# Value projection regrouped to four heads per weight chunk, with weight staging, pipeline buffers and scratch space re-budgeted

A Trainium2 kernel in Tile, reviewed for correctness before it was run.

## The reference

~~~python
import math
import jax, jax.numpy as jnp
from jax import lax
import numpy as np
D_MODEL = 1024
BATCH = 1
SEQ = 512
DEPTH = 2
EXPAND = 2
BRANCH = EXPAND * D_MODEL
N_HEADS = 16
QK_HALF = 64
V_DIM = 2 * QK_HALF
QK_WIDTH = N_HEADS * 2 * QK_HALF
N_MIXERS = 2
CHUNK = 128
SGU_GROUPS = 16
SGU_GROUP_DIM = BRANCH // SGU_GROUPS
N_BUCKETS = 32
MAX_DISTANCE = 128
Q_BLOCK = 128
EPS = 1e-6
N_ATTN = (DEPTH + 1) // 2
N_SGU = DEPTH // 2
kernel_name = "hybrid_diffattn_chunked_sgu"
def rms_norm(x, g):
    xf = x.astype(jnp.float32)
    y = xf * lax.rsqrt(jnp.mean(xf * xf, axis=-1, keepdims=True) + EPS)
    return (y * g.astype(jnp.float32)).astype(x.dtype)
def t5_bucket(rel):
    n = jnp.maximum(-rel, 0)
    max_exact = N_BUCKETS // 2
    nf = jnp.maximum(n, 1).astype(jnp.float32)
    large = max_exact + (jnp.log(nf / max_exact) / math.log(MAX_DISTANCE / max_exact)
                         * (N_BUCKETS - max_exact)).astype(jnp.int32)
    large = jnp.minimum(large, N_BUCKETS - 1)
    return jnp.where(n < max_exact, n, large)
def diff_attention_branch(h, w_in, lq1, lk1, lq2, lk2, subln_g, rel_bias, lam_init):
    B, S, _ = h.shape
    proj = h @ w_in
    q = proj[..., :QK_WIDTH].reshape(B, S, N_HEADS, 2, QK_HALF)
    k = proj[..., QK_WIDTH:2 * QK_WIDTH].reshape(B, S, N_HEADS, 2, QK_HALF)
    v = proj[..., 2 * QK_WIDTH:2 * QK_WIDTH + BRANCH].reshape(B, S, N_HEADS, V_DIM)
    gate = proj[..., 2 * QK_WIDTH + BRANCH:]
    lam = (jnp.exp(jnp.sum(lq1.astype(jnp.float32) * lk1.astype(jnp.float32)))
           - jnp.exp(jnp.sum(lq2.astype(jnp.float32) * lk2.astype(jnp.float32))) + lam_init)
    q = q.transpose(3, 0, 2, 1, 4)
    k = k.transpose(3, 0, 2, 1, 4)
    v = v.transpose(0, 2, 1, 3)
    k1, k2 = k[0], k[1]
    nb = S // Q_BLOCK
    qb = q.reshape(2, B, N_HEADS, nb, Q_BLOCK, QK_HALF).transpose(3, 0, 1, 2, 4, 5)
    k_pos = jnp.arange(S, dtype=jnp.int32)
    scale = QK_HALF ** -0.5
    table = rel_bias.astype(jnp.float32)
    def block(args):
        i, q_i = args
        q_pos = i * Q_BLOCK + jnp.arange(Q_BLOCK, dtype=jnp.int32)
        rel = k_pos[None, :] - q_pos[:, None]
        bias = table[t5_bucket(rel)].transpose(2, 0, 1)
        causal = rel <= 0
        def probs(qq, kk):
            s = jnp.einsum('bhqd,bhkd->bhqk', qq, kk).astype(jnp.float32) * scale + bias
            s = jnp.where(causal, s, -jnp.inf)
            return jax.nn.softmax(s, axis=-1)
        a = probs(q_i[0], k1) - lam * probs(q_i[1], k2)
        return jnp.einsum('bhqk,bhkd->bhqd', a.astype(v.dtype), v)
    o = lax.map(block, (jnp.arange(nb, dtype=jnp.int32), qb))
    o = o.transpose(1, 0, 3, 2, 4).reshape(B, S, N_HEADS, V_DIM)
    o = rms_norm(o, subln_g) * (1.0 - lam_init)
    o = o.reshape(B, S, BRANCH)
    return o * jax.nn.silu(gate)
def spatial_gating_branch(h, w_in, v_gain, w_s, b_s):
    B, S, _ = h.shape
    proj = h @ w_in
    u = proj[..., :BRANCH]
    v = rms_norm(proj[..., BRANCH:2 * BRANCH], v_gain)
    gate = proj[..., 2 * BRANCH:]
    v = v.reshape(B, S // CHUNK, CHUNK, SGU_GROUPS, SGU_GROUP_DIM)
    causal = jnp.tril(jnp.ones((CHUNK, CHUNK), dtype=bool))
    w = jnp.where(causal[None], w_s, jnp.zeros((), w_s.dtype))
    y = jnp.einsum('gts,bcsgd->bctgd', w, v) + b_s.T[:, :, None]
    y = y.reshape(B, S, BRANCH)
    return u * y * jax.nn.silu(gate)
def setup_inputs(seed: int = 0) -> dict:
    key = jax.random.key(seed)
    ks = jax.random.split(key, 17)
    f32 = jnp.float32
    n = lambda k, shape, s: jax.random.normal(k, shape, f32) * s
    return {
        "x": n(ks[0], (BATCH, SEQ, D_MODEL), 1.0),
        "rel_bias": n(ks[1], (N_BUCKETS, N_HEADS), 0.5),
        "attn_norm": 1.0 + n(ks[2], (N_ATTN, D_MODEL), 0.02),
        "attn_w_in": n(ks[3], (N_ATTN, D_MODEL, 2 * QK_WIDTH + 2 * BRANCH), D_MODEL ** -0.5),
        "attn_lam_q1": n(ks[4], (N_ATTN, QK_HALF), 0.1),
        "attn_lam_k1": n(ks[5], (N_ATTN, QK_HALF), 0.1),
        "attn_lam_q2": n(ks[6], (N_ATTN, QK_HALF), 0.1),
        "attn_lam_k2": n(ks[7], (N_ATTN, QK_HALF), 0.1),
        "attn_subln": 1.0 + n(ks[8], (N_ATTN, V_DIM), 0.02),
        "attn_w_out": n(ks[9], (N_ATTN, BRANCH, D_MODEL), BRANCH ** -0.5),
        "sgu_norm": 1.0 + n(ks[10], (N_SGU, D_MODEL), 0.02),
        "sgu_w_in": n(ks[11], (N_SGU, D_MODEL, 3 * BRANCH), D_MODEL ** -0.5),
        "sgu_v_norm": 1.0 + n(ks[12], (N_SGU, BRANCH), 0.02),
        "sgu_w_s": n(ks[13], (N_SGU, SGU_GROUPS, CHUNK, CHUNK), CHUNK ** -0.5),
        "sgu_b_s": 1.0 + n(ks[14], (N_SGU, SGU_GROUPS, CHUNK), 0.02),
        "sgu_w_out": n(ks[15], (N_SGU, BRANCH, D_MODEL), BRANCH ** -0.5),
        "final_norm": 1.0 + n(ks[16], (D_MODEL,), 0.02),
    }
def reference(x, rel_bias, attn_norm, attn_w_in, attn_lam_q1, attn_lam_k1, attn_lam_q2,
              attn_lam_k2, attn_subln, attn_w_out, sgu_norm, sgu_w_in, sgu_v_norm, sgu_w_s,
              sgu_b_s, sgu_w_out, final_norm):
    for i in range(DEPTH):
        j = i // N_MIXERS
        if i % N_MIXERS == 0:
            lam_init = 0.8 - 0.6 * math.exp(-0.3 * i)
            h = rms_norm(x, attn_norm[j])
            y = diff_attention_branch(h, attn_w_in[j], attn_lam_q1[j], attn_lam_k1[j],
                                      attn_lam_q2[j], attn_lam_k2[j], attn_subln[j],
                                      rel_bias, lam_init)
            x = x + y @ attn_w_out[j]
        else:
            h = rms_norm(x, sgu_norm[j])
            y = spatial_gating_branch(h, sgu_w_in[j], sgu_v_norm[j], sgu_w_s[j], sgu_b_s[j])
            x = x + y @ sgu_w_out[j]
    return rms_norm(x, final_norm)
_drawn_inputs = setup_inputs
def setup_inputs(seed=0):
    import zlib
    import numpy as np
    out = dict(_drawn_inputs(seed))
    spreads = {}
    factors = {'attn_lam_k1': 3.421,
     'attn_lam_q2': 3.625,
     'attn_subln': 5.257,
     'sgu_norm': 3.438,
     'sgu_v_norm': 8.0,
     'sgu_b_s': 6.214,
     'final_norm': 2.856}
    for name, (base, spread) in spreads.items():
        noise = np.random.default_rng([zlib.crc32(name.encode()), seed]).standard_normal(out[name].shape)
        drawn = base * np.exp(spread * noise) if base else spread * noise
        out[name] = __import__('jax').numpy.asarray(drawn.astype(out[name].dtype))
    for name, factor in factors.items():
        out[name] = (out[name] * factor).astype(out[name].dtype)
    return out
~~~

## The kernel before

This version passed the check below.

~~~python
import math
from contextlib import ExitStack
import numpy as np
import concourse.bass as bass
import concourse.tile as tile
from concourse import mybir
from concourse.masks import make_identity
F32 = mybir.dt.float32
F32R = mybir.dt.float32r
I32 = mybir.dt.int32
AF = mybir.ActivationFunctionType
ALU = mybir.AluOpType
P = 128
D = 1024
S = 512
BR = 2048
NH = 16
HALF = 64
NB = S // P
KD = D // P
KB = BR // P
NBUCK = 32
MAXD = 128
EPS = 1e-6
LAM_INIT = 0.8 - 0.6 * math.exp(0.0)
NEG = -3.0e38
TLEN = 640
def bucket_onehot():
    n = (S - 1) - np.arange(TLEN)
    nn = np.maximum(n, 0)
    half = NBUCK // 2
    nf = np.maximum(nn, 1).astype(np.float32)
    large = half + (
        np.log(nf / np.float32(half)) / np.float32(math.log(MAXD / half)) * np.float32(NBUCK - half)
    ).astype(np.int32)
    large = np.minimum(large, NBUCK - 1)
    b = np.where(nn < half, nn, large)
    b = np.where(n < 0, NBUCK, b)
    oh = np.zeros((NBUCK + 1, TLEN), np.float32)
    oh[b, np.arange(TLEN)] = 1.0
    return oh
def build(ctx, tc, x, rel_bias, attn_norm, w_in, lq1, lk1, lq2, lk2, subln, w_out,
          sgu_norm, sgu_w_in, sgu_v_norm, sgu_w_s, sgu_b_s, sgu_w_out, final_norm, onehot, out):
    nc = tc.nc
    def pool(name, bufs, **kw):
        return ctx.enter_context(tc.tile_pool(name=name, bufs=bufs, **kw))
    const = pool("const", 1)
    wraw = pool("wraw", 2)
    wsp = pool("wsp", 2)
    act = pool("act", 1)
    small = pool("small", 3)
    psum = pool("psum", 8, space=bass.MemoryType.PSUM)
    dram = pool("dram", 1, space=bass.MemoryType.DRAM)
    def bank(name):
        return psum.tile([P, S], F32, tag="ps", name=name)
    def in_src(w, n0):
        return w[0, :, n0:n0 + 2 * P].rearrange("(k p) n -> p k n", p=P), [KD, 2 * P]
    def wide_src(w, c, n0):
        return w[0, c * S:(c + 1) * S, n0:n0 + S].rearrange("(k p) n -> p k n", p=P), [4, S]
    chunks = []
    for p in range(NH // 2):
        for base in (2 * BR, 0, BR):
            chunks.append(in_src(w_in, base + p * 2 * P))
        if p == 0:
            for c in range(NH // 2):
                chunks.append(in_src(w_in, 3 * BR + c * 2 * P))
    for m in range(2):
        for c in range(4):
            chunks.append(wide_src(w_out, c, m * S))
    for c in range(2 * BR // S):
        chunks.append(wide_src(sgu_w_in, c % 2, BR + c // 2 * S))
    for c in range(NH // 2):
        for base in (2 * BR, 0):
            chunks.append(in_src(sgu_w_in, base + c * 2 * P))
    for m in range(2):
        for c in range(4):
            chunks.append(wide_src(sgu_w_out, c, m * S))
    raws, splits = {}, {}
    PIECES = 4
    def load(i):
        if i < len(chunks) and i not in raws:
            src, shape = chunks[i]
            raws[i] = wraw.tile([P] + shape, F32, tag="raw", name="raw")
            n = shape[0] // (2 if i == 0 else 1)
            for k in range(0, shape[0], n):
                nc.sync.dma_start(raws[i][:, k:k + n], src[:, k:k + n])
    def split(i, piece):
        if i >= len(chunks):
            return
        load(i)
        shape = chunks[i][1]
        if i not in splits:
            splits[i] = [wsp.tile([P] + shape, F32R, tag=t, name=t) for t in ("hi", "lo")] + [0]
        hi, lo, done = splits[i]
        if piece < done:
            return
        splits[i][2] = piece + 1
        n = shape[0] // PIECES
        sl = slice(piece * n, (piece + 1) * n)
        nc.scalar.copy(hi[:, sl], raws[i][:, sl])
        eng = nc.gpsimd if i < 2 else nc.vector
        eng.tensor_tensor(lo[:, sl], raws[i][:, sl], hi[:, sl].bitcast(F32), ALU.subtract)
    class Chunk:
        def __init__(self, i, n):
            for p in range(PIECES):
                split(i, p)
            load(i + 1)
            load(i + 2)
            self.i, self.n, self.t = i, n, 0
            self.hi, self.lo = splits[i][0], splits[i][1]
        def tick(self):
            self.t += 1
            for p in range(PIECES):
                if self.t >= self.n * (p + 1) // (PIECES + 1):
                    split(self.i + 1, p)
    xr = const.tile([P, NB, D], F32, name="xr")
    gb = const.tile([P, D], F32, name="gb")
    xv = x[0].rearrange("(b p) d -> p b d", p=P)
    nc.sync.dma_start(xr[:, 0, :], xv[:, 0, :])
    nc.sync.dma_start(gb, attn_norm.broadcast_to([P, D]))
    nc.sync.dma_start(xr[:, 1, :], xv[:, 1, :])
    load(0)
    for b in range(2, NB):
        nc.sync.dma_start(xr[:, b, :], xv[:, b, :])
    ident = const.tile([P, P], F32, name="ident")
    make_identity(nc, ident)
    flip = const.tile([P, P], F32, name="flip")
    nc.vector.tensor_copy(flip, ident[:, ::-1])
    MAGIC = 1597463007.0 - 2.0 ** 22 - 2.0 ** 30
    def newton(dst, v, n):
        y = small.tile([P, n], F32, name=f"ry{n}")
        u = small.tile([P, n], F32, name=f"ru{n}")
        nc.vector.tensor_scalar(y.bitcast(I32), v.bitcast(I32), -0.5, MAGIC, ALU.mult, ALU.add)
        for it in range(3):
            if n == 1:
                nc.vector.scalar_tensor_tensor(u, y, v, y, ALU.mult, ALU.mult)
            else:
                nc.vector.tensor_tensor(u, y, v, ALU.mult)
                nc.vector.tensor_tensor(u, u, y, ALU.mult)
            nc.vector.scalar_tensor_tensor(dst if it == 2 else y, u, 1.5, y, ALU.add, ALU.mult)
    def rsqrt(dst, ssum, n, scale):
        v = small.tile([P, n], F32, name=f"rv{n}")
        nc.vector.tensor_scalar(v, ssum, -0.5 * scale, -0.5 * EPS, ALU.mult, ALU.add)
        newton(dst, v, n)
    hT = [act.tile([P, KD, S], F32R, name=f"hT{i}") for i in range(2)]
    yT = act.tile([P, KB, S], F32, name="yT")
    junk = act.tile([P, S], F32, name="junk")
    sq = [[const.tile([P, 2], F32, name=f"sq{r}_{b}") for b in range(NB)] for r in range(3)]
    hv = [{}, {}, {}]
    def square(r, b, m=None):
        sl = slice(0, D) if m is None else slice(m * S, (m + 1) * S)
        c = 0 if m is None else m
        drop = yT[:, KB - 2:KB, :].rearrange("p k n -> p (k n)") if m is None else junk
        nc.scalar.activation(drop, xr[:, b, sl], AF.Square, accum_out=sq[r][b][:, c:c + 1])
        if c == 0:
            hv[r][b] = const.tile([P, 1], F32, name=f"hv{r}_{b}")
    def row_scale(r, b, halves):
        rs = small.tile([P, 1], F32, name="rs")
        if halves:
            nc.vector.scalar_tensor_tensor(hv[r][b], sq[r][b][:, 1:2], -0.5 / D, hv[r][b], ALU.mult, ALU.add)
        else:
            half_mean(r, b)
        newton(rs, hv[r][b], 1)
        return rs
    def half_mean(r, b):
        nc.vector.tensor_scalar(hv[r][b], sq[r][b][:, 0:1], -0.5 / D, -0.5 * EPS, ALU.mult, ALU.add)
    hi_last, hT_last, xs_last = [None], [None], [None]
    def norm_rows(r, b):
        rs = row_scale(r, b, r > 0)
        xs = small.tile([P, D], F32, name="xs", bufs=2)
        for m in range(2):
            ms = slice(m * S, (m + 1) * S)
            xs_last[0] = nc.vector.scalar_tensor_tensor(xs[:, ms], xr[:, b, ms], rs, gb[:, ms], ALU.mult, ALU.mult)
        sl = slice(b * P, (b + 1) * P)
        for q in range(KD // 4):
            pt = bank("ptx")
            for j in range(4):
                k = 4 * q + j
                nc.tensor.transpose(pt[:, j * P:(j + 1) * P], xs[:, k * P:(k + 1) * P], ident)
            pq = pt.rearrange("p (j n) -> p j n", n=P)
            hi_last[0] = nc.scalar.copy(hT[0][:, 4 * q:4 * q + 4, sl], pq)
            hT_last[0] = nc.vector.tensor_tensor(hT[1][:, 4 * q:4 * q + 4, sl], pq, hT[0][:, 4 * q:4 * q + 4, sl].bitcast(F32),
                                    ALU.subtract)
    def proj_t(ps, w, c):
        cs = slice(c * P, (c + 1) * P)
        for k in range(KD):
            nc.tensor.matmul(ps, lhsT=w.hi[:, k, cs], rhs=hT[0][:, k, :], start=(k == 0), stop=False)
            nc.tensor.matmul(ps, lhsT=w.hi[:, k, cs], rhs=hT[1][:, k, :], start=False, stop=False)
            nc.tensor.matmul(ps, lhsT=w.lo[:, k, cs], rhs=hT[0][:, k, :], start=False, stop=(k == KD - 1))
            w.tick()
            yield
    def proj_n(ps, w, b, lo_last=False):
        bs = slice(b * P, (b + 1) * P)
        terms = ((0, w.hi), (0, w.lo), (1, w.hi))
        if lo_last:
            order = [(k, t) for t in (0, 2) for k in range(KD)] + [(k, 1) for k in range(KD)]
        else:
            order = [(k, t) for k in range(KD) for t in range(3)]
        n = len(order)
        for i, (k, t) in enumerate(order):
            a, m = terms[t]
            nc.tensor.matmul(ps, lhsT=hT[a][:, k, bs], rhs=m[:, k, :], start=(i == 0), stop=(i == n - 1))
            if i % 6 == 5:
                w.tick()
                yield
    def out_half(i0, m, store, cs=range(4), acc=None, finish=None):
        for c in cs:
            w = Chunk(i0 + c, 16)
            yh, yl = store(c)
            for i in range(4):
                k = 4 * c + i
                nc.scalar.copy(yh[:, i], yT[:, k, :])
                nc.vector.tensor_tensor(yl[:, i], yT[:, k, :], yh[:, i].bitcast(F32), ALU.subtract)
            for b in range(NB):
                bs = slice(b * P, (b + 1) * P)
                for j in range(4):
                    k = 4 * c + j
                    nc.tensor.matmul(acc[b], lhsT=yh[:, j, bs], rhs=w.hi[:, j, :], start=(k == 0), stop=False)
                    nc.tensor.matmul(acc[b], lhsT=yh[:, j, bs], rhs=w.lo[:, j, :], start=False, stop=False)
                    nc.tensor.matmul(acc[b], lhsT=yl[:, j, bs], rhs=w.hi[:, j, :], start=False, stop=(k == KB - 1))
                    w.tick()
                    yield
                if c == 3:
                    finish(b)
    def run(g):
        for _ in g:
            pass
    def hT_store(c):
        o = 4 * (c % 2)
        return hT[0][:, o:o + 4, :], hT[1][:, o:o + 4, :]
    def residual(r, m, acc):
        def finish(b):
            ms = slice(m * S, (m + 1) * S)
            add = nc.vector.tensor_tensor(xr[:, b, ms], acc[b], xr[:, b, ms], ALU.add)
            square(r, b, m)
            if m == 0:
                half_mean(r, b)
            return add
        return finish
    scope = tc.tile_pool(name="att", bufs=2)
    att = scope.__enter__()
    QKV = {}
    def prepare(r, b):
        for bb in ([0, 1] if b == 0 else [b + 1]):
            if bb < NB:
                square(r, bb)
        norm_rows(r, b)
    def project_pair(p, norm=None):
        i0 = 3 * p + (NH // 2 if p else 0)
        if norm is not None:
            prepare(norm, 0)
            with tc.issue_after(xs_last[0].ins):
                for piece in range(PIECES):
                    split(i0, piece)
        w = Chunk(i0, 16)
        v = att.tile([P, NB, 2 * P], F32, name="v")
        for bb in range(2):
            ps = bank("psv")
            for i in range(2):
                b = 2 * bb + i
                for u, _ in enumerate(proj_n(ps[:, i * 2 * P:(i + 1) * 2 * P], w, b, norm is not None and b == 0)):
                    yield
                    if norm is not None and u == 1 and b + 1 < NB:
                        prepare(norm, b + 1)
            nc.scalar.copy(v[:, 2 * bb:2 * bb + 2, :], ps.rearrange("p (b n) -> p b n", b=2))
        qk = []
        for which in range(2):
            w = Chunk(i0 + 1 + which, 16)
            for j in range(2):
                ps = bank("psqk")
                yield from proj_t(ps, w, j)
                th = att.tile([P, NB, P], F32R, tag="qkh", name="qkh", bufs=6)
                tl = att.tile([P, NB, P], F32R, tag="qkl", name="qkl", bufs=6)
                sc = HALF ** -0.5 if which == 0 else 1.0
                pr = ps.rearrange("p (b n) -> p b n", b=NB)
                if which == 0:
                    pr = pr[:, :, ::-1]
                nc.scalar.activation(th, pr, AF.Copy, scale=sc)
                nc.vector.scalar_tensor_tensor(tl, pr, sc, th.bitcast(F32), ALU.mult, ALU.subtract)
                qk.append((th, tl))
        QKV[p] = qk, v
    run(project_pair(0, 0))
    late = ExitStack()
    for last in (hi_last[0], hT_last[0]):
        late.enter_context(tc.issue_after(last.ins))
    setup = tc.tile_pool(name="setup", bufs=1)
    stp = setup.__enter__()
    lt = stp.tile([P, 4, HALF], F32, name="lt")
    for i, t in enumerate((lq1, lk1, lq2, lk2)):
        nc.scalar.dma_start(lt[:, i, :], t.broadcast_to([P, HALF]))
    lj = stp.tile([P, HALF], F32, name="lj")
    ls = const.tile([P, 2], F32, name="ls")
    for i in range(2):
        nc.vector.tensor_tensor_reduce(out=lj, in0=lt[:, 2 * i, :], in1=lt[:, 2 * i + 1, :], scale=1.0,
                                       scalar=0.0, op0=ALU.mult, op1=ALU.add, accum_out=ls[:, i:i + 1])
    le = const.tile([P, 2], F32, name="le")
    neglam = const.tile([P, 1], F32, name="neglam")
    NV = KB + 1
    vecs = stp.tile([NV, P], F32, name="vecs")
    nc.scalar.dma_start(vecs[0:KB], sgu_v_norm.rearrange("o (k p) -> (o k) p", p=P))
    nc.scalar.dma_start(vecs[KB:NV], subln)
    pv = bank("pv")
    nc.tensor.transpose(pv[:, 0:NV], vecs, ident[0:NV, 0:NV])
    cols = const.tile([P, NV], F32, name="cols")
    nc.vector.tensor_copy(cols, pv[:, 0:NV])
    gv = cols[:, 0:KB]
    gsub = const.tile([P, 1], F32, name="gsub")
    nc.vector.tensor_scalar(gsub, cols[:, KB:NV], 1.0 - LAM_INIT, None, ALU.mult)
    tabx = stp.tile([NBUCK + 1, NH], F32, name="tabx")
    nc.vector.memset(tabx[NBUCK:NBUCK + 1], NEG)
    nc.scalar.dma_start(tabx[0:NBUCK], rel_bias)
    oh = yT[0:NBUCK + 1, 0:2, :].rearrange("p k n -> p (k n)")[:, 0:TLEN]
    nc.scalar.dma_start(oh, onehot)
    tb = dram.tile([NH, TLEN], F32, name="tb")
    for c in range(2):
        pt = bank("pt")
        sl = slice(c * (TLEN // 2), (c + 1) * (TLEN // 2))
        nc.tensor.matmul(pt[0:NH, 0:TLEN // 2], lhsT=tabx, rhs=oh[:, sl], start=True, stop=True)
        tbs = stp.tile([NH, TLEN // 2], F32, name="tbs")
        nc.vector.tensor_copy(tbs, pt[0:NH, 0:TLEN // 2])
        nc.scalar.dma_start(tb[:, sl], tbs)
    setup.__exit__(None, None, None)
    late.close()
    for c in range(NH // 2):
        w = Chunk(3 + c, 16)
        for j in range(2):
            ps = bank("psg")
            run(proj_t(ps, w, j))
            nc.scalar.activation(yT[:, 2 * c + j, :], ps, AF.Silu)
    nc.scalar.activation(le, ls, AF.Exp)
    nc.vector.tensor_tensor(neglam, le[:, 1:2], le[:, 0:1], ALU.subtract)
    nc.vector.tensor_scalar(neglam, neglam, -LAM_INIT, None, ALU.add)
    class Head:
        def __init__(self, h):
            self.h = h
            qk, self.v = QKV[h // 2]
            self.q, self.k = qk[h % 2], qk[2 + h % 2]
            self.bias = self.po = None
            self.left = NB
        def need_bias(self):
            if self.bias is None:
                self.bias = att.tile([P, S], F32, name="bias")
                nc.gpsimd.dma_start(self.bias, bass.AP(tensor=tb.tensor, offset=tb.offset + self.h * TLEN,
                                                       ap=[[1, P], [1, S]]))
        def normalise(self):
            ssq = small.tile([P, NB], F32, name="ssq")
            self.on = att.tile([P, NB, P], F32, name="on")
            for ii in range(NB):
                nc.scalar.activation(self.on[:, ii, :], self.po[:, ii * P:(ii + 1) * P], AF.Square,
                                     accum_out=ssq[:, ii:ii + 1])
            rs = small.tile([P, NB], F32, name="rso")
            rsqrt(rs, ssq, NB, 1.0 / P)
            nc.vector.tensor_tensor(self.on, self.po.rearrange("p (b n) -> p b n", b=NB),
                                    rs.unsqueeze(2).broadcast_to([P, NB, P]), ALU.mult)
        def close(self):
            pt = bank("pto")
            for i in range(NB):
                nc.tensor.transpose(pt[:, i * P:(i + 1) * P], self.on[:, i, :], flip)
            nc.vector.scalar_tensor_tensor(yT[:, self.h, :], pt, gsub, yT[:, self.h, :], ALU.mult, ALU.mult)
    class Group:
        def __init__(self, *parts):
            self.parts, col = [], 0
            for hd, i in parts:
                n = (i + 1) * P
                self.parts.append((hd, i, slice(col, col + n)))
                col += n
            self.width = col
        def scores(self):
            m = len(self.parts)
            ps = [bank("pss") for _ in range(2)]
            for hd, i, cs in self.parts:
                hd.need_bias()
                for t, (a, c) in enumerate(((0, 0), (0, 1), (1, 0))):
                    for f in range(2):
                        fs = slice(f * HALF, (f + 1) * HALF)
                        nc.tensor.matmul(ps[f][:, cs], lhsT=hd.q[a][fs, i],
                                         rhs=hd.k[c][fs, 0:i + 1].rearrange("p b n -> p (b n)"),
                                         start=(t == 0), stop=(t == 2))
            self.e = e = [att.tile([P, S], F32, name=f"e{f}", bufs=3 - f) for f in range(2)]
            nm = small.tile([P, 4], F32, name="nm")
            l = small.tile([P, 4], F32, name="l")
            for j, (hd, i, cs) in enumerate(self.parts):
                n = (i + 1) * P
                for f in range(2):
                    col = slice(2 * j + f, 2 * j + f + 1)
                    nc.vector.tensor_tensor_reduce(out=e[f][:, cs], in0=ps[f][:, cs], in1=hd.bias[:, S - n:S],
                                                   scale=-1.0, scalar=-NEG, op0=ALU.add, op1=ALU.min,
                                                   accum_out=nm[:, col])
                    nc.scalar.activation(e[f][:, cs], e[f][:, cs], AF.Exp, scale=-1.0, bias=nm[:, col],
                                         accum_out=l[:, col])
            r = small.tile([P, 4], F32, name="r")
            r2 = small.tile([P, 2], F32, name="r2")
            nc.vector.reciprocal(r[:, 0:2 * m], l[:, 0:2 * m])
            nc.vector.tensor_scalar(r2[:, 0:m], r[:, 1:2 * m:2], neglam, None, ALU.mult)
            for j, (hd, i, cs) in enumerate(self.parts):
                nc.vector.tensor_scalar(e[0][:, cs], e[0][:, cs], r[:, 2 * j:2 * j + 1], None, ALU.mult)
                nc.vector.scalar_tensor_tensor(e[0][:, cs], e[1][:, cs], r2[:, j:j + 1], e[0][:, cs],
                                               ALU.mult, ALU.add)
        def flip(self):
            pa = bank("pa")
            for c in range(0, self.width, P):
                nc.tensor.transpose(pa[:, c:c + P], self.e[0][:, c:c + P], ident)
            self.at = att.tile([P, S], F32, name="at", bufs=3)
            nc.scalar.copy(self.at[:, 0:self.width], pa[:, 0:self.width])
        def values(self):
            for hd, i, cs in self.parts:
                if hd.po is None:
                    hd.po = bank("po")
                j = hd.h % 2
                for b in range(i + 1):
                    c = cs.start + b * P
                    nc.tensor.matmul(hd.po[:, i * P:(i + 1) * P], lhsT=self.at[:, c:c + P],
                                     rhs=hd.v[:, b, j * P:(j + 1) * P], start=(b == 0), stop=(b == i))
                hd.left -= 1
                if hd.left == 0:
                    hd.normalise()
    def attention_steps(heads):
        one, two = heads
        groups = [Group((one, 3)), Group((one, 2), (one, 0)), Group((one, 1), (two, 1)), Group((two, 3)),
                  Group((two, 2), (two, 0))]
        slots = [[] for _ in range(len(groups) + 5)]
        for t, g in enumerate(groups):
            slots[t].append((2, g.scores))
            slots[t + 2].append((0, g.flip))
            slots[t + 3].append((1, g.values))
        slots[7].append((3, one.close))
        slots[9].append((3, two.close))
        return [[f for _, f in sorted(sl, key=lambda z: z[0])] for sl in slots]
    def interleave(slots, filler, units):
        n = len(slots)
        done = 0
        for t, sl in enumerate(slots):
            for f in sl:
                f()
            want = units * (t + 1) // n
            while done < want:
                if next(filler, StopIteration) is StopIteration:
                    break
                done += 1
        run(filler)
    for p in range(1, NH // 2):
        interleave(attention_steps([Head(2 * p - 2), Head(2 * p - 1)]), project_pair(p), 48)
    i0 = NH // 2 + 3 * (NH // 2)
    acc = [bank(f"acc{b}") for b in range(NB)]
    interleave(attention_steps([Head(NH - 2), Head(NH - 1)]), out_half(i0, 0, hT_store, range(3), acc), 48)
    scope.__exit__(None, None, None)
    run(out_half(i0, 0, hT_store, [3], acc, residual(1, 0, acc)))
    yps = tc.tile_pool(name="yp", bufs=2)
    yp = yps.__enter__()
    def yp_store(c):
        return [yp.tile([P, 4, S], F32R, tag=t, name=t) for t in ("yh", "yl")]
    acc = [bank(f"acc{b}") for b in range(NB)]
    nc.scalar.dma_start(gb, sgu_norm.broadcast_to([P, D]))
    run(out_half(i0 + 4, 1, yp_store, range(4), acc, residual(1, 1, acc)))
    yps.__exit__(None, None, None)
    scope = tc.tile_pool(name="sgu", bufs=2)
    sp = scope.__enter__()
    wsn = yT[:, 0:4, :].rearrange("p k (g s) -> p (k g) s", s=P)
    nc.gpsimd.dma_start(wsn, sgu_w_s[0].rearrange("g t s -> t g s"))
    nc.gpsimd.affine_select(wsn, wsn, pattern=[[0, KB], [-1, P]], compare_op=ALU.is_ge, fill=0.0, base=0,
                            channel_multiplier=1)
    bs_bc = sp.tile([P, KB * P], F32, name="bs_bc", bufs=1)
    nc.gpsimd.dma_start(bs_bc, sgu_b_s.rearrange("o g t -> o (g t)").broadcast_to([P, KB * P]))
    wst = sp.tile([P, KB, P], F32, name="wst", bufs=1)
    i0 += 8
    vn = sp.tile([P, NB, BR], F32, name="vn", bufs=1)
    vss = const.tile([P, NB, BR // S], F32, name="vss")
    acc = {}
    norm_rows(1, 0)
    for c in range(2 * BR // S):
        w = Chunk(i0 + c, 16)
        for b in range(NB):
            bs = slice(b * P, (b + 1) * P)
            if c % 2 == 0:
                acc[b] = bank("vacc")
            for j in range(4):
                k = 4 * (c % 2) + j
                nc.tensor.matmul(acc[b], lhsT=hT[0][:, k, bs], rhs=w.hi[:, j, :], start=(k == 0), stop=False)
                nc.tensor.matmul(acc[b], lhsT=hT[0][:, k, bs], rhs=w.lo[:, j, :], start=False, stop=False)
                nc.tensor.matmul(acc[b], lhsT=hT[1][:, k, bs], rhs=w.hi[:, j, :], start=False, stop=(k == KD - 1))
                w.tick()
                if c == 0 and j == 1 and b + 1 < NB:
                    norm_rows(1, b + 1)
            if c % 2:
                nc.scalar.activation(junk, acc[b], AF.Square, accum_out=vss[:, b, c // 2:c // 2 + 1])
                nc.vector.tensor_copy(vn[:, b, c // 2 * S:(c // 2 + 1) * S], acc[b])
        if 3 <= c < 3 + KB // 4:
            q = c - 3
            pt = bank("ptw")
            for j in range(4):
                nc.tensor.transpose(pt[:, j * P:(j + 1) * P], wsn[:, 4 * q + j, :], ident)
            nc.vector.tensor_copy(wst[:, 4 * q:4 * q + 4, :], pt.rearrange("p (g t) -> p g t", t=P))
    vs = small.tile([P, NB], F32, name="vs")
    vrs = const.tile([P, NB], F32, name="vrs")
    nc.vector.tensor_reduce(vs, vss, mybir.AxisListType.X, ALU.add)
    rsqrt(vrs, vs, NB, 1.0 / BR)
    for b in range(NB):
        nc.vector.tensor_scalar(vn[:, b, :], vn[:, b, :], vrs[:, b:b + 1], None, ALU.mult)
    i0 += 8
    for c in range(KB // 2):
        w = Chunk(i0 + 2 * c, 16)
        sg = []
        for j in range(2):
            ps = bank("psgt")
            run(proj_t(ps, w, j))
            sg.append(sp.tile([P, S], F32, name="sg", bufs=3))
            nc.scalar.activation(sg[j], ps, AF.Silu)
        w = Chunk(i0 + 2 * c + 1, 16)
        for j in range(2):
            g = 2 * c + j
            py = bank("psy")
            for b in range(NB):
                nc.tensor.matmul(py[:, b * P:(b + 1) * P], lhsT=vn[:, b, g * P:(g + 1) * P], rhs=wst[:, g, :],
                                 start=True, stop=True)
            yb = sp.tile([P, NB, P], F32, name="yb")
            bb = bs_bc[:, g * P:(g + 1) * P].unsqueeze(1).broadcast_to([P, NB, P])
            nc.vector.scalar_tensor_tensor(yb, py.rearrange("p (b t) -> p b t", b=NB), gv[:, g:g + 1], bb,
                                           ALU.mult, ALU.add)
            ybf = yb.rearrange("p b t -> p (b t)")
            nc.vector.tensor_tensor(ybf, ybf, sg[j], ALU.mult)
            ps = bank("psu")
            run(proj_t(ps, w, j))
            nc.vector.tensor_tensor(yT[:, g, :], ps, ybf, ALU.mult)
    i0 += 16
    scope.__exit__(None, None, None)
    yps = tc.tile_pool(name="yp2", bufs=2)
    yp = yps.__enter__()
    fin = yp.tile([P, D], F32, name="fin", bufs=1)
    nc.scalar.dma_start(fin, final_norm.rearrange("(o d) -> o d", o=1).broadcast_to([P, D]))
    acc = [bank(f"acc{b}") for b in range(NB)]
    run(out_half(i0, 0, hT_store, range(4), acc, residual(2, 0, acc)))
    for b in range(NB):
        nc.vector.tensor_tensor(xr[:, b, 0:S], xr[:, b, 0:S], fin[:, 0:S], ALU.mult)
    ov = out[0].rearrange("(b p) d -> p b d", p=P)
    acc = [bank(f"acc{b}") for b in range(NB)]
    last = residual(2, 1, acc)
    def emit(b):
        rs = row_scale(2, b, True)
        nc.scalar.activation(xr[:, b, 0:S], xr[:, b, 0:S], AF.Copy, scale=rs)
        nc.vector.scalar_tensor_tensor(xr[:, b, S:D], xr[:, b, S:D], rs, fin[:, S:D], ALU.mult, ALU.mult)
        for m in range(2):
            nc.sync.dma_start(ov[:, b, m * S:(m + 1) * S], xr[:, b, m * S:(m + 1) * S])
    def finish(b):
        add = last(b)
        if b < NB - 2:
            emit(b)
        elif b == NB - 1:
            emit(b - 1)
            with tc.issue_after(add.ins):
                emit(b)
    run(out_half(i0 + 4, 1, yp_store, range(4), acc, finish))
    yps.__exit__(None, None, None)
_INS = ["x", "rel_bias", "attn_norm", "attn_w_in", "attn_lam_q1", "attn_lam_k1", "attn_lam_q2", "attn_lam_k2",
        "attn_subln", "attn_w_out", "sgu_norm", "sgu_w_in", "sgu_v_norm", "sgu_w_s", "sgu_b_s", "sgu_w_out",
        "final_norm"]
def kernel(**inputs):
    import concourse.bacc as bacc
    from concourse.bass_utils import run_bass_kernel_spmd
    nc = bacc.Bacc("TRN2", target_bir_lowering=False, num_devices=1)
    arrays, args = {}, []
    named = [(n, np.ascontiguousarray(inputs[n])) for n in _INS] + [("onehot", bucket_onehot())]
    for name, a in named:
        arrays[f"in_{name}"] = a
        args.append(nc.dram_tensor(f"in_{name}", a.shape, mybir.dt.from_np(a.dtype), kind="ExternalInput").ap())
    args.append(nc.dram_tensor("out_y", (1, S, D), F32, kind="ExternalOutput").ap())
    with tile.TileContext(nc) as tc, ExitStack() as ctx:
        build(ctx, tc, *args)
    r = run_bass_kernel_spmd(nc, [arrays], core_ids=[0])
    return r.results[0]["out_y"]
~~~

## The change

The change projects V for four heads at a time from two wide 512-column chunks, so that each value matmul streams a full PSUM bank, and it spreads the projection of one group over two attention passes. Raw weights are staged as half-chunk tiles in three slots, and split weights get three slots, so two value chunks can stay live while the next chunk is split. SBUF is recovered by keeping the norm gain, the scaled rows and the setup scratch in idle rows of `yT`, and by trimming `on` and `at`. The gain is broadcast with a one-row matmul, and the last Q/K projection now flows into the first output-projection units over the final two attention passes.

~~~diff
--- before.py
+++ after.py
@@ -44,10 +44,10 @@
     nc = tc.nc
     def pool(name, bufs, **kw):
         return ctx.enter_context(tc.tile_pool(name=name, bufs=bufs, **kw))
     const = pool("const", 1)
-    wraw = pool("wraw", 2)
-    wsp = pool("wsp", 2)
+    wraw = pool("wraw", 3)
+    wsp = pool("wsp", 3)
     act = pool("act", 1)
     small = pool("small", 3)
     psum = pool("psum", 8, space=bass.MemoryType.PSUM)
     dram = pool("dram", 1, space=bass.MemoryType.DRAM)
@@ -57,14 +57,25 @@
         return w[0, :, n0:n0 + 2 * P].rearrange("(k p) n -> p k n", p=P), [KD, 2 * P]
     def wide_src(w, c, n0):
         return w[0, c * S:(c + 1) * S, n0:n0 + S].rearrange("(k p) n -> p k n", p=P), [4, S]
     chunks = []
-    for p in range(NH // 2):
-        for base in (2 * BR, 0, BR):
-            chunks.append(in_src(w_in, base + p * 2 * P))
-        if p == 0:
-            for c in range(NH // 2):
-                chunks.append(in_src(w_in, 3 * BR + c * 2 * P))
+    def add_values(g):
+        first = len(chunks)
+        chunks.extend(wide_src(w_in, c, 2 * BR + g * S) for c in range(2))
+        return first
+    def add_pair(p):
+        first = len(chunks)
+        chunks.extend(in_src(w_in, base + p * 2 * P) for base in (0, BR))
+        return first
+    v_at, qk_at = {0: add_values(0)}, {0: add_pair(0)}
+    gate_at = len(chunks)
+    for c in range(NH // 2):
+        chunks.append(in_src(w_in, 3 * BR + c * 2 * P))
+    for p in range(1, NH // 2):
+        qk_at[p] = add_pair(p)
+        if p % 2 and p < NH // 2 - 1:
+            v_at[p // 2 + 1] = add_values(p // 2 + 1)
+    out_at = len(chunks)
     for m in range(2):
         for c in range(4):
             chunks.append(wide_src(w_out, c, m * S))
     for c in range(2 * BR // S):
@@ -79,12 +90,14 @@
     PIECES = 4
     def load(i):
         if i < len(chunks) and i not in raws:
             src, shape = chunks[i]
-            raws[i] = wraw.tile([P] + shape, F32, tag="raw", name="raw")
-            n = shape[0] // (2 if i == 0 else 1)
-            for k in range(0, shape[0], n):
-                nc.sync.dma_start(raws[i][:, k:k + n], src[:, k:k + n])
+            n = shape[0] // 2
+            raws[i] = [wraw.tile([P, n, shape[1]], F32, tag="raw", name="raw") for _ in range(2)]
+            m = n // (2 if i == 0 else 1)
+            for h, raw in enumerate(raws[i]):
+                for k in range(0, n, m):
+                    nc.sync.dma_start(raw[:, k:k + m], src[:, h * n + k:h * n + k + m])
     def split(i, piece):
         if i >= len(chunks):
             return
         load(i)
@@ -96,11 +109,11 @@
             return
         splits[i][2] = piece + 1
         n = shape[0] // PIECES
         sl = slice(piece * n, (piece + 1) * n)
-        nc.scalar.copy(hi[:, sl], raws[i][:, sl])
-        eng = nc.gpsimd if i < 2 else nc.vector
-        eng.tensor_tensor(lo[:, sl], raws[i][:, sl], hi[:, sl].bitcast(F32), ALU.subtract)
+        raw = raws[i][piece // 2][:, piece % 2 * n:(piece % 2 + 1) * n]
+        nc.scalar.copy(hi[:, sl], raw)
+        nc.vector.tensor_tensor(lo[:, sl], raw, hi[:, sl].bitcast(F32), ALU.subtract)
     class Chunk:
         def __init__(self, i, n):
             for p in range(PIECES):
                 split(i, p)
@@ -112,17 +125,24 @@
             self.t += 1
             for p in range(PIECES):
                 if self.t >= self.n * (p + 1) // (PIECES + 1):
                     split(self.i + 1, p)
+    yT0 = act.tile([P, KB, S], F32, name="yT")
     xr = const.tile([P, NB, D], F32, name="xr")
-    gb = const.tile([P, D], F32, name="gb")
+    gb = yT0[:, 8:10, :].rearrange("p k n -> p (k n)")
     xv = x[0].rearrange("(b p) d -> p b d", p=P)
+    grow = yT0[0:1, 0:2, :].rearrange("p k n -> p (k n)")
     nc.sync.dma_start(xr[:, 0, :], xv[:, 0, :])
-    nc.sync.dma_start(gb, attn_norm.broadcast_to([P, D]))
-    nc.sync.dma_start(xr[:, 1, :], xv[:, 1, :])
+    nc.scalar.dma_start(grow, attn_norm)
     load(0)
-    for b in range(2, NB):
+    for b in range(1, NB):
         nc.sync.dma_start(xr[:, b, :], xv[:, b, :])
+    ones = const.tile([1, P], F32, name="ones")
+    nc.vector.memset(ones, 1.0)
+    for m in range(2):
+        pg = bank("pg")
+        nc.tensor.matmul(pg, lhsT=ones, rhs=grow[:, m * S:(m + 1) * S], start=True, stop=True)
+        nc.scalar.copy(gb[:, m * S:(m + 1) * S], pg)
     ident = const.tile([P, P], F32, name="ident")
     make_identity(nc, ident)
     flip = const.tile([P, P], F32, name="flip")
     nc.vector.tensor_copy(flip, ident[:, ::-1])
@@ -142,9 +162,9 @@
         v = small.tile([P, n], F32, name=f"rv{n}")
         nc.vector.tensor_scalar(v, ssum, -0.5 * scale, -0.5 * EPS, ALU.mult, ALU.add)
         newton(dst, v, n)
     hT = [act.tile([P, KD, S], F32R, name=f"hT{i}") for i in range(2)]
-    yT = act.tile([P, KB, S], F32, name="yT")
+    yT = yT0
     junk = act.tile([P, S], F32, name="junk")
     sq = [[const.tile([P, 2], F32, name=f"sq{r}_{b}") for b in range(NB)] for r in range(3)]
     hv = [{}, {}, {}]
     def square(r, b, m=None):
@@ -166,9 +186,9 @@
         nc.vector.tensor_scalar(hv[r][b], sq[r][b][:, 0:1], -0.5 / D, -0.5 * EPS, ALU.mult, ALU.add)
     hi_last, hT_last, xs_last = [None], [None], [None]
     def norm_rows(r, b):
         rs = row_scale(r, b, r > 0)
-        xs = small.tile([P, D], F32, name="xs", bufs=2)
+        xs = yT[:, 4 + 2 * (b % 2):6 + 2 * (b % 2), :].rearrange("p k n -> p (k n)")
         for m in range(2):
             ms = slice(m * S, (m + 1) * S)
             xs_last[0] = nc.vector.scalar_tensor_tensor(xs[:, ms], xr[:, b, ms], rs, gb[:, ms], ALU.mult, ALU.mult)
         sl = slice(b * P, (b + 1) * P)
@@ -238,35 +258,47 @@
             return add
         return finish
     scope = tc.tile_pool(name="att", bufs=2)
     att = scope.__enter__()
-    QKV = {}
     def prepare(r, b):
         for bb in ([0, 1] if b == 0 else [b + 1]):
             if bb < NB:
                 square(r, bb)
         norm_rows(r, b)
-    def project_pair(p, norm=None):
-        i0 = 3 * p + (NH // 2 if p else 0)
+    QK, V = {}, {}
+    def project_values(g, blocks, norm=None):
+        i0 = v_at[g]
         if norm is not None:
             prepare(norm, 0)
             with tc.issue_after(xs_last[0].ins):
                 for piece in range(PIECES):
                     split(i0, piece)
-        w = Chunk(i0, 16)
-        v = att.tile([P, NB, 2 * P], F32, name="v")
-        for bb in range(2):
-            ps = bank("psv")
-            for i in range(2):
-                b = 2 * bb + i
-                for u, _ in enumerate(proj_n(ps[:, i * 2 * P:(i + 1) * 2 * P], w, b, norm is not None and b == 0)):
-                    yield
-                    if norm is not None and u == 1 and b + 1 < NB:
-                        prepare(norm, b + 1)
-            nc.scalar.copy(v[:, 2 * bb:2 * bb + 2, :], ps.rearrange("p (b n) -> p b n", b=2))
+        if blocks[0] == 0:
+            V[g] = att.tile([P, NB, S], F32, name="v"), [Chunk(i0, 8), None]
+        v, w = V[g]
+        for two in (blocks[i:i + 2] for i in range(0, len(blocks), 2)):
+            ps = {b: bank("psv") for b in two}
+            for half in range(2):
+                if w[half] is None:
+                    w[half] = Chunk(i0 + 1, 24)
+                for b in two:
+                    bs = slice(b * P, (b + 1) * P)
+                    for j in range(4):
+                        k = 4 * half + j
+                        for a, m in ((0, w[half].hi), (0, w[half].lo), (1, w[half].hi)):
+                            nc.tensor.matmul(ps[b], lhsT=hT[a][:, k, bs], rhs=m[:, j, :],
+                                             start=(k == 0 and a == 0 and m is w[half].hi),
+                                             stop=(k == KD - 1 and a == 1))
+                        w[half].tick()
+                        yield
+                        if norm is not None and j == 1 and b + 1 < NB and half == b // 2:
+                            prepare(norm, b + 1)
+            for b in two:
+                nc.scalar.copy(v[:, b, :], ps[b])
+    def project_qk(p):
         qk = []
         for which in range(2):
-            w = Chunk(i0 + 1 + which, 16)
+            w = Chunk(qk_at[p] + which, 16)
             for j in range(2):
                 ps = bank("psqk")
                 yield from proj_t(ps, w, j)
                 th = att.tile([P, NB, P], F32R, tag="qkh", name="qkh", bufs=6)
@@ -277,19 +309,20 @@
                     pr = pr[:, :, ::-1]
                 nc.scalar.activation(th, pr, AF.Copy, scale=sc)
                 nc.vector.scalar_tensor_tensor(tl, pr, sc, th.bitcast(F32), ALU.mult, ALU.subtract)
                 qk.append((th, tl))
-        QKV[p] = qk, v
-    run(project_pair(0, 0))
+        QK[p] = qk
+    run(project_values(0, range(NB), 0))
+    run(project_qk(0))
     late = ExitStack()
     for last in (hi_last[0], hT_last[0]):
         late.enter_context(tc.issue_after(last.ins))
     setup = tc.tile_pool(name="setup", bufs=1)
     stp = setup.__enter__()
-    lt = stp.tile([P, 4, HALF], F32, name="lt")
+    lt = yT[:, 12, 0:4 * HALF].rearrange("p (i h) -> p i h", i=4)
     for i, t in enumerate((lq1, lk1, lq2, lk2)):
         nc.scalar.dma_start(lt[:, i, :], t.broadcast_to([P, HALF]))
-    lj = stp.tile([P, HALF], F32, name="lj")
+    lj = yT[:, 12, 4 * HALF:5 * HALF]
     ls = const.tile([P, 2], F32, name="ls")
     for i in range(2):
         nc.vector.tensor_tensor_reduce(out=lj, in0=lt[:, 2 * i, :], in1=lt[:, 2 * i + 1, :], scale=1.0,
                                        scalar=0.0, op0=ALU.mult, op1=ALU.add, accum_out=ls[:, i:i + 1])
@@ -315,15 +348,15 @@
     for c in range(2):
         pt = bank("pt")
         sl = slice(c * (TLEN // 2), (c + 1) * (TLEN // 2))
         nc.tensor.matmul(pt[0:NH, 0:TLEN // 2], lhsT=tabx, rhs=oh[:, sl], start=True, stop=True)
-        tbs = stp.tile([NH, TLEN // 2], F32, name="tbs")
+        tbs = yT[0:NH, 10 + c, 0:TLEN // 2]
         nc.vector.tensor_copy(tbs, pt[0:NH, 0:TLEN // 2])
         nc.scalar.dma_start(tb[:, sl], tbs)
     setup.__exit__(None, None, None)
     late.close()
     for c in range(NH // 2):
-        w = Chunk(3 + c, 16)
+        w = Chunk(gate_at + c, 16)
         for j in range(2):
             ps = bank("psg")
             run(proj_t(ps, w, j))
             nc.scalar.activation(yT[:, 2 * c + j, :], ps, AF.Silu)
@@ -332,9 +365,9 @@
     nc.vector.tensor_scalar(neglam, neglam, -LAM_INIT, None, ALU.add)
     class Head:
         def __init__(self, h):
             self.h = h
-            qk, self.v = QKV[h // 2]
+            qk, self.v = QK[h // 2], V[h // 4][0]
             self.q, self.k = qk[h % 2], qk[2 + h % 2]
             self.bias = self.po = None
             self.left = NB
         def need_bias(self):
@@ -343,9 +376,9 @@
                 nc.gpsimd.dma_start(self.bias, bass.AP(tensor=tb.tensor, offset=tb.offset + self.h * TLEN,
                                                        ap=[[1, P], [1, S]]))
         def normalise(self):
             ssq = small.tile([P, NB], F32, name="ssq")
-            self.on = att.tile([P, NB, P], F32, name="on")
+            self.on = att.tile([P, NB, P], F32, name="on", bufs=1)
             for ii in range(NB):
                 nc.scalar.activation(self.on[:, ii, :], self.po[:, ii * P:(ii + 1) * P], AF.Square,
                                      accum_out=ssq[:, ii:ii + 1])
             rs = small.tile([P, NB], F32, name="rso")
@@ -399,15 +432,15 @@
         def flip(self):
             pa = bank("pa")
             for c in range(0, self.width, P):
                 nc.tensor.transpose(pa[:, c:c + P], self.e[0][:, c:c + P], ident)
-            self.at = att.tile([P, S], F32, name="at", bufs=3)
+            self.at = att.tile([P, S], F32, name="at", bufs=2)
             nc.scalar.copy(self.at[:, 0:self.width], pa[:, 0:self.width])
         def values(self):
             for hd, i, cs in self.parts:
                 if hd.po is None:
                     hd.po = bank("po")
-                j = hd.h % 2
+                j = hd.h % NB
                 for b in range(i + 1):
                     c = cs.start + b * P
                     nc.tensor.matmul(hd.po[:, i * P:(i + 1) * P], lhsT=self.at[:, c:c + P],
                                      rhs=hd.v[:, b, j * P:(j + 1) * P], start=(b == 0), stop=(b == i))
@@ -422,12 +455,12 @@
         for t, g in enumerate(groups):
             slots[t].append((2, g.scores))
             slots[t + 2].append((0, g.flip))
             slots[t + 3].append((1, g.values))
-        slots[7].append((3, one.close))
+        slots[6].append((3, one.close))
         slots[9].append((3, two.close))
         return [[f for _, f in sorted(sl, key=lambda z: z[0])] for sl in slots]
-    def interleave(slots, filler, units):
+    def interleave(slots, filler, units, drain=True):
         n = len(slots)
         done = 0
         for t, sl in enumerate(slots):
             for f in sl:
@@ -436,23 +469,40 @@
             while done < want:
                 if next(filler, StopIteration) is StopIteration:
                     break
                 done += 1
-        run(filler)
-    for p in range(1, NH // 2):
-        interleave(attention_steps([Head(2 * p - 2), Head(2 * p - 1)]), project_pair(p), 48)
-    i0 = NH // 2 + 3 * (NH // 2)
-    acc = [bank(f"acc{b}") for b in range(NB)]
-    interleave(attention_steps([Head(NH - 2), Head(NH - 1)]), out_half(i0, 0, hT_store, range(3), acc), 48)
+        if drain:
+            run(filler)
+    i0 = out_at
+    acc = {}
+    def last_units():
+        yield from project_qk(NH // 2 - 1)
+        for b in range(NB):
+            acc[b] = bank(f"acc{b}")
+        yield from out_half(i0, 0, hT_store, range(3), acc)
+    def units(p):
+        if p % 2:
+            yield from project_qk(p)
+            yield from project_values(p // 2 + 1, range(2))
+        else:
+            yield from project_values(p // 2, range(2, NB))
+            yield from project_qk(p)
+    rest = last_units()
+    for p in range(1, NH // 2 + 1):
+        steps = attention_steps([Head(2 * p - 2), Head(2 * p - 1)])
+        if p < NH // 2 - 1:
+            interleave(steps, units(p), 48)
+        else:
+            interleave(steps, rest, 40, p == NH // 2)
     scope.__exit__(None, None, None)
     run(out_half(i0, 0, hT_store, [3], acc, residual(1, 0, acc)))
     yps = tc.tile_pool(name="yp", bufs=2)
     yp = yps.__enter__()
     def yp_store(c):
         return [yp.tile([P, 4, S], F32R, tag=t, name=t) for t in ("yh", "yl")]
     acc = [bank(f"acc{b}") for b in range(NB)]
+    run(out_half(i0 + 4, 1, yp_store, range(4), acc, residual(1, 1, acc)))
     nc.scalar.dma_start(gb, sgu_norm.broadcast_to([P, D]))
-    run(out_half(i0 + 4, 1, yp_store, range(4), acc, residual(1, 1, acc)))
     yps.__exit__(None, None, None)
     scope = tc.tile_pool(name="sgu", bufs=2)
     sp = scope.__enter__()
     wsn = yT[:, 0:4, :].rearrange("p k (g s) -> p (k g) s", s=P)
~~~

## The check

The check is the build for the chip, then a run in the instruction-level simulator with its race detector on. The run must end, and the outputs must be finite and agree with the reference within bounds. The ways it can end:

A. it passes
B. a data race: two accesses to the same memory (SBUF, PSUM or DRAM) that nothing orders, a PSUM bank conflict among them
C. a semaphore race: a wait that different increments can meet, or an increment or clear that is not ordered with a wait and can change what the wait sees
D. deadlock or hang: instructions wait on each other for ever, whether the build finds the cycle, the simulator stops, or the run times out
E. NaN or inf turns up in an output or on the way
F. wrong values: finite, but they differ from the reference by more than the check allows
G. a read of memory that was never written or still holds another tile's data, or an access out of bounds
H. the build refuses the kernel: no space, an operand or instruction that the hardware rules do not allow, or a check of the builder such as low-precision accumulation
I. the chip stops the program with an error

## The review, before the run

**Least trusted place: the order of the first norm inside `project_values(0, range(NB), 0)`.** Block `b` of `hT` is written only by `norm_rows(0, b)`, which is reached through `prepare`. The loop nest is now `two`, then `half`, then `b in two`, then `j`. The trigger is `j == 1 and b + 1 < NB and half == b // 2`.

- Before the loop: `prepare(norm, 0)`.
- two=(0,1), half 0, b=0: `0 == 0`, so block 1 is prepared before b=1 reads it.
- two=(0,1), half 0, b=1: `0 == 0`, so block 2 is prepared.
- two=(0,1), half 1: no trigger for either block.
- two=(2,3), half 0, b=2: `0 == 1` is false, so nothing is prepared.
- two=(2,3), half 0, b=3: the matmuls use `lhsT=hT[a][:, k, bs]` for k=0..3 and columns 384:512. Nothing has written these yet.
- two=(2,3), half 1, b=2, j=1: only now does `prepare(norm, 3)` run.

Twelve matmuls (four k, three terms each) therefore read both `hT` tiles before their first write. Tile derives dependencies from program order, so the later write becomes a WAR successor of these reads and cannot be moved ahead of them. `hT` sits in `act` with one buffer, has no earlier tenant, and no other code fills those columns this early. `half == b % 2` would have prepared block 3 in time; `b // 2` does not. The bytes are NaN-filled.

**SBUF space.** The main terms per partition:
- `xr`, `ident`, `flip` and `ones`: 17.5 KiB.
- `wraw` 3×4 = 12 KiB and `wsp` 6×8 = 48 KiB.
- `act`: 66 KiB.
- `att`: 60 KiB.
- `setup`: about 0.6 KiB.

The sum is about 204 KiB, plus roughly 2.5 KiB of small tiles at 32-byte padding. The Trainium skill's SBUF page gives about 208 KiB usable, so it is tight but fits.

**Raw slots.** The second half of chunk i+2 waits for the first half of chunk i+1, which is freed by later `split` calls on ACT and DVE. Those do not wait on that DMA, so there is no cycle.

**Split slots.** Two live value chunks plus the next chunk make three. The slot for chunk i0+3 is freed by value matmuls that come earlier in the code.

**PSUM.** In program order the filler holds at most four banks (`acc`), `po` one, and `pss` two transiently. The eight banks suffice.

**`on` with one buffer.** `one.close` moved to slot 6, and `two` normalises in slot 7. Safe.

**`at` with two buffers.** At most two groups lie between flip and values. Safe.

**`qkh`/`qkl` with six.** The third new tile is written at unit 25, after `one`'s scores finish in slot 2. Safe.

**V and QK indexing.** `V[h // 4]` with `hd.h % NB` matches 512-column groups, and each group is complete before its first head. `QK[7]` is set on the 33rd of the 40 units in pass 7, before `Head(14)`.

**Chunk order.** Values 0–1, pair 2–3, gates 4–11, then 12–31; `out_at` is 32, which matches the order of use.

**`yT` aliases.** Gain in rows 8–9, scaled rows 4–7, square scratch 14–15, lambda scratch 12, table scratch 10–11. Live ranges are disjoint or ordered by Tile. The `sgu_norm` DMA now follows the second `out_half`, so it does not overwrite attention output.

**Accumulation flags.** `start` holds only for k=0 with the first term, `stop` only for k=7 with the last. Each block owns a whole bank.

**Numerics.** The ones-row matmul multiplies by 1.0, and the hi/lo scheme is unchanged.

The only ambiguity is whether the unwritten read is reported as such or as the NaN it yields.

Chances: A 2%, B 1%, C 0%, D 2%, E 36%, F 2%, G 54%, H 3%, I 0%.

Forecast: G.

## The result

The version read memory that it had not written, or went out of bounds.

~~~text
RuntimeError: Attempt to read data for sbuf tensor hT0_103 (id: 13) accessed memory that's uninitialized
~~~

## The repair

A later version passed the same check. Against the failing version:

~~~diff
--- before.py
+++ after.py
@@ -290,7 +290,7 @@
                                              stop=(k == KD - 1 and a == 1))
                         w[half].tick()
                         yield
-                        if norm is not None and j == 1 and b + 1 < NB and half == b // 2:
+                        if norm is not None and j == 1 and b + 1 < NB and half == 0:
                             prepare(norm, b + 1)
             for b in two:
                 nc.scalar.copy(v[:, b, :], ps[b])
~~~

## Why

The fault is the guard that decides when the next row block is normalised:

`if norm is not None and j == 1 and b + 1 < NB and half == b // 2:`

Column block `b` of both `hT` tiles gets its first data only from `norm_rows(0, b)`, which `prepare(norm, b)` calls. The values of block `b` read it as `lhsT=hT[a][:, k, bs]`. Block `b` must therefore be prepared earlier in program order than the first matmul that reads it.

In the version before, `project_pair` walked the blocks one at a time and finished all k-steps of a block before going on. A call to `prepare(norm, b + 1)` inside block `b` was always early enough. The new `project_values` takes blocks in pairs and puts the weight half outside the block: `two`, then `half`, then `b`, then `j`. Each `j` yields once, so the order for group 0 counts out as follows.

| Units | two | half | b | Prepared at j == 1 |
|---|---|---|---|---|
| before the loop | – | – | – | block 0 |
| 1–4 | (0, 1) | 0 | 0 | block 1 |
| 5–8 | (0, 1) | 0 | 1 | block 2 |
| 9–16 | (0, 1) | 1 | 0, 1 | none |
| 17–20 | (2, 3) | 0 | 2 | none, since `0 == 1` is false |
| 21–24 | (2, 3) | 0 | 3 | none, since `b + 1 < NB` is false |
| 25–28 | (2, 3) | 1 | 2 | block 3, after unit 26 |

Units 21 to 24 read columns 384 to 511 of `hT` for k = 0 to 3, and nothing has written them. Each unit issues three matmuls, so twelve matmuls read unwritten bytes: eight from `hT[0]` and four from `hT[1]`.

The first term of each unit uses `a` = 0, and the tool names `hT0_103`, which is the tile created with `name=f"hT{i}"` and i = 0. Tile keeps program order between a read and a later write of the same bytes. The late `prepare(norm, 3)` is thus ordered behind these reads and cannot supply them.

The repair changes one condition, `half == b // 2` to `half == 0`. Blocks 1, 2 and 3 are now prepared during half 0 of blocks 0, 1 and 2, each exactly once. Block 3 is written after unit 18, before unit 21 reads it. This cures the fault, because the data that the reads need now precedes them; no initial fill was added to quiet the checker.

No other line differs between the failing and the passing version. The re-budgeted pools, the `yT` aliases, the one-row gain matmul and the new chunk order therefore did not cause this failure.

The message gives neither the columns nor the instruction, so unit 21 as the first bad read comes from counting in the code. The run stopped at the read, so it does not show what values would have followed.

## On a chip

On a chip the fault would do harm: the twelve matmuls would take whatever bytes lay in those `hT` columns, so the values of block 3 for heads 0 to 3 would be wrong, and with them output rows 384 to 511. This rests on the code, namely the program order and the causal, 128-row structure; no chip run is shown.

## The review in hindsight

The review was right, in both cause and letter. The deciding step was to write the new loop nest out trip by trip and evaluate the guard in each: "two=(2,3), half 0, b=2: `0 == 1` is false, so nothing is prepared", followed by block 3 being read. It then closed the way out by noting that Tile would treat the late write as a successor of the reads and that no other code fills those columns so early.

It left 36% on E because the unwritten bytes are also NaN. The run reported the read itself, before any NaN was seen. Its alternative guard, `half == b % 2`, also prepares blocks 1, 2 and 3 once each before their first reads, by the same count; it is not run.

One safe line was thinner than it looks: the `qkh`/`qkl` count, "the third new tile is written at unit 25", holds for the passes that begin with `project_qk`. Passes that begin with 16 value units reach it at unit 41, which is later and so also safe.

## What to carry to other kernels

When a loop nest is reordered, re-derive every guard inside it that triggers the production of later data. List the trips in the new order, and mark for each block the trip that writes it and the first trip that reads it. Tile takes its dependencies from program order, so a producer written after a consumer of the same bytes is not moved ahead of it. A guard that prepares the first blocks in time can still be late for the last, so evaluate it for every block.
